# A change to a kernel

A Trainium2 kernel in raw Bass. Each change is traced through the code before it is run; then its result is given, and at the end why.

## The inputs

From the reference program:

~~~python
D_MODEL = 1024
BATCH = 1
SEQ = 512
DEPTH = 1
GRID_W = 64
CTX_LEN = 256
MIX_WIDTH = D_MODEL
HG_WIDTH = MIX_WIDTH // 2
HG_HEADS = 4
HG_KDIM = 128
HG_KEYS = HG_HEADS * HG_KDIM
HG_VDIM = HG_WIDTH // HG_HEADS
SC_WIDTH = MIX_WIDTH - HG_WIDTH
CONV_W = 3
CHUNK = 32
N_EXPERTS = 16
EC_CAPACITY = 2
EXPERT_DFF = 2 * D_MODEL
N_MOD = 6
EPS = 1e-6
IN_COLS = 3 * HG_KEYS + 2 * HG_WIDTH + 3 * SC_WIDTH
D_MIX = D_MODEL
HEAD_DIM = 64
RWKV_HEADS = 6
D_RWKV = RWKV_HEADS * HEAD_DIM
DECAY_LORA = 64
AAA_LORA = 64
GATE_LORA = 128
RWKV_LNX_EPS = 64e-5
MOBA_HEADS = 6
D_MOBA = MOBA_HEADS * HEAD_DIM
MOBA_BLOCK = 256
MOBA_TOPK = 3
MOBA_QCHUNK = 32
GMLP_GROUPS = 4
D_GMLP = GMLP_GROUPS * HEAD_DIM
GMLP_CHUNK = 128
D_FF = ((8 * D_MODEL // 3 + 255) // 256) * 256
NORM_EPS = 1e-6
A_COLS = 3 * D_RWKV + DECAY_LORA + AAA_LORA + GATE_LORA
B_COLS = 3 * D_MOBA
C_COLS = 2 * D_GMLP
D_IN = A_COLS + B_COLS + C_COLS
_first_inputs = second_inputs
_narrow_inputs = second_inputs
def setup_inputs(seed=0):
    out = dict(first_inputs(seed))
    for name, value in second_inputs(seed + 1).items():
        if name != "x":
            out[name + "_2"] = value
    for name, value in third_inputs(seed + 2).items():
        if name != "x":
            out[name + "_3"] = value
    return out
def setup_inputs(seed=0):
    import zlib
    import numpy as np
    out = dict(_drawn_inputs(seed))
    spreads = {}
    factors = {}
    for name, (base, spread) in spreads.items():
        noise = np.random.default_rng([zlib.crc32(name.encode()), seed]).standard_normal(out[name].shape)
        drawn = base * np.exp(spread * noise) if base else spread * noise
        out[name] = jnp.asarray(drawn.astype(out[name].dtype))
    for name, factor in factors.items():
        out[name] = (out[name] * factor).astype(out[name].dtype)
    return out
~~~

## The kernel

This version passes the check below. Parts that the changes do not touch are left out, as marked.

~~~python
from contextlib import ExitStack
import numpy as np
import concourse.bass as bass
from concourse import mybir
F32 = mybir.dt.float32
U32 = mybir.dt.uint32
I32 = mybir.dt.int32
ALU = mybir.AluOpType
ACT = mybir.ActivationFunctionType
AX = mybir.AxisListType
P = 128
D = 1024
T = 512
TC = 256
KD = D // P
TT = T // P
# ... lines 17 to 32 left out
RING = 3
EXP_CHUNKS = 3 * D * DFF1 // (P * P * WT)
PRODUCTS = [
# ... lines 36 to 40 left out
    ("win2", 24, 8, 4),
# ... lines 42 to 44 left out
    ("ffin2", 2 * NFF2, 8, 4),
# ... lines 46 to 52 left out
    ("ff1_3", 32, 8, 4),
# ... lines 54 to 88 left out
class Semaphores:
# ... lines 90 to 95 left out
    def next(self, reader, name, step=1):
        self.seen[reader, name] = self.seen.get((reader, name), 0) + step
        return self.seen[reader, name]
def three_blocks(nc, x_in, ctx_in, vec_in, const_in, levels_in, pos_in, w_in, out):
    with ExitStack() as stack:
        S = Semaphores(nc, stack)
        sb = lambda name, shape, dt=F32: stack.enter_context(nc.sbuf_tensor(name, shape, dt))
        ring = sb("ring", [P, RING, WT, P])
        X = sb("X", [P, KD, T])
        H = sb("H", [P, KD, T])
        A = sb("A", [P, ARENA, T])
# ... lines 107 to 148 left out
        def weight_tile(name, n, wide=1):
            g = CHUNK0[name] + n // WT
            if n % WT == 0:
                nc.tensor.wait_ge(S[f"loaded{g % RING}"], 16 * (g // RING + 1))
            v = ring[:, g % RING, n % WT:n % WT + wide, :]
# ... lines 154 to 167 left out
        def products_loop(name, moving, rounds, f0=0, k_tiles=8):
            per = WT // k_tiles
            assert (RING * per) % 4 == 0 and f0 % per == 0
            with nc.tensor.Fori(0, rounds) as i:
                for s in range(RING):
                    g = CHUNK0[name] + f0 // per + s
                    nc.tensor.wait_ge(S[f"loaded{g % RING}"], i * 16 + 16 * (g // RING + 1))
                    for j in range(per):
                        f = f0 + s * per + j
                        b = (BANK0[name] + f) % 4
                        nc.tensor.wait_ge(S[f"drained{b}"], i * (RING * per // 4) + bank_uses(name, f))
                        for k in range(k_tiles):
                            mm = nc.tensor.matmul(PS[:, b, :], ring[:, g % RING, j * k_tiles + k, :], moving(k),
# ... lines 181 to 184 left out
        def first_products(pe, name, raw, sums, norm_at=4):
            base = S.next("pe", "raw", 8) - 8
            banks = [open_bank(name, f) for f in range(4)]
            for k in range(8):
                pe.wait_ge(S["raw"], base + k + 1)
                for f in range(4):
                    mm = nc.tensor.matmul(banks[f], weight_tile(name, 8 * f + k), raw(k), start=k == 0, stop=k == 7)
# ... lines 192 to 195 left out
                if k == norm_at:
                    for n, tile in enumerate(sums):
                        pe.wait_ge(S["sumsq"], S.next("pe", "sumsq"))
                        nc.tensor.matmul(PS[:, 5 + n, :], mean, tile, start=True, stop=True).then_inc(S["mean"], 1)
        def other_products(name, moving, nf):
            rounds = (nf - 4) // (RING * WT // 8)
            f0 = 4 + rounds * (RING * WT // 8)
# ... lines 203 to 210 left out
        for _name, _pairs, _t, _s0, _s1, _pu in (("win2", 10, 32, 40, 44, 48), ("ffin2", 20, 32, 40, 44, 48),
                                                 ("ff1_3", 14, 40, 48, 36, 32)):
            quarter = lambda n: A[:, n:n + 2, :].rearrange("p a t -> p (a t)").rearrange("p (k t) -> p k t", t=TC)
            sums = lambda n: [A[:, n + j, :].rearrange("p (a b) -> p a b", b=P) for j in range(4)]
            part = lambda n: A[:, _pu + n // 2, n % 2 * TC:(n % 2 + 1) * TC]
            FAST[_name] = (at, _pairs, [quarter(_t + 2 * j) for j in range(4)], (sums(_s0), sums(_s1)),
# ... lines 217 to 219 left out
        def pair_weights(name, p):
            g = CHUNK0[name] + 1 + p // 2
            return g, blocks(ring[:, g % RING, 16 * (p % 2):16 * (p % 2) + 16, :].rearrange("q a b -> q a b"))
        def pair_bank(p, n):
            return PS[:, 4 * ((p + 1) % 2) + n, 0:TC]
        def fast_products(pe, name):
            u0, pairs, (T1, T2, T3, T4), S_, _ = FAST[name]
            base_t, base_h = S.next("pe", "tsum", 4) - 4, S.next("pe", "h_ready", 8) - 8
            for p in range(pairs):
                u = u0 + p
                g, (A11, A12, A21, A22) = pair_weights(name, p)
                S1, S2, S3, S4 = S_[p % 2]
                if p % 2 == 0:
                    pe.wait_ge(S[f"loaded{g % RING}"], 16 * (g // RING + 1))
                if p == 0:
                    pe.wait_ge(S["h_ready"], base_h + 4)
                if p == 1:
                    all_drained(pe, name, 4)
                if p >= 2:
                    pe.wait_ge(S["c11"], u - 1)
                def product(n, w, x, more=False):
                    for k in range(4):
                        mm = nc.tensor.matmul(pair_bank(p, n), w[:, k, :], x[:, k, :], start=k == 0 and not more,
                                              stop=k == 3, skip_group_check=more)
                        if n == k == 0 and not more and p % 2 == 0:
                            mm.then_inc(S["chunk_used"], 1)
                    mm.then_inc(S["quarter"], 1)
                product(0, A11, HQ[0][0])
                if p == 0:
                    pe.wait_ge(S["tsum"], base_t + 2)
                pe.wait_ge(S["wsum"], 3 * u + 2)
                product(1, S2, T2)
                if p == 0:
                    pe.wait_ge(S["tsum"], base_t + 3)
                if p >= 2:
                    pe.wait_ge(S["c21"], u - 1)
                product(2, S3, T3)
                if p >= 2:
                    pe.wait_ge(S["c12"], u - 1)
                product(3, S1, T1)
                if p == 0:
                    pe.wait_ge(S["h_ready"], base_h + 8)
                pe.wait_ge(S["p1"], u + 1)
                product(0, A12, HQ[1][0], True)
                pe.wait_ge(S["wsum"], 3 * u + 3)
                pe.wait_ge(S["c22"], u + 1)
                product(3, S4, HQ[1][1], True)
                if p == 0:
                    pe.wait_ge(S["tsum"], base_t + 4)
                product(2, A22, T4, True)
        def fast_inputs_dve(dve, name):
            T1, T2, T3, T4 = FAST[name][2]
            tt = nc.vector.tensor_tensor
            base = S.next("dve", "tsum", 4) - 4
            dve.wait_ge(S["h_ready"], S.next("dve", "h_ready", 0))
            tt(T1, HQ[0][1], HQ[0][0], ALU.subtract).then_inc(S["tsum"], 1)
            dve.wait_ge(S["tsum"], base + 1)
            tt(T2, HQ[1][1], T1, ALU.subtract).then_inc(S["tsum"], 1)
# ... lines 278 to 301 stand in the diff
            u = u0 + p
            act.wait_ge(S["quarter"], 7 * u + 1)
            nc.scalar.activation(p1, pair_bank(p, 0), ACT.Copy).then_inc(S["p1"], 1)
            act.wait_ge(S["quarter"], 7 * u + 5)
            nc.scalar.activation(dst[:, 0:TC], pair_bank(p, 0), func).then_inc(S["c11"], 1)
        def fast_out_dve(dve, name, p, one, two):
            u0, _, _, _, (p1, u2, u3) = FAST[name]
            u = u0 + p
            tt = nc.vector.tensor_tensor
            if u:
                dve.wait_ge(S["c21"], u)
# ... lines 313 to 326 stand in the diff
            tt(two[:, 0:TC], pair_bank(p, 2), u2, ALU.add).then_inc(S["c21"], 1)
        def fast_end(name):
            return FAST[name][0] + FAST[name][1]
        def link(eng, engine, ins):
            ins.then_inc(S[f"{engine}_step"], 1)
            eng.wait_ge(S[f"{engine}_step"], S.next(engine, f"{engine}_step"))
        def norm_squares(act, src, sq, n):
            for k in range(n):
                nc.scalar.activation(sq(k), src(k), ACT.Square).then_inc(S["squared"], 1)
        def norm_sum(pe, sq, n, bank, stat=None):
            for k in range(n):
                pe.wait_ge(S["squared"], S.next("pe", "squared"))
                mm = nc.tensor.matmul(bank, ones if stat is None else stat, sq(k), start=k == 0, stop=k == n - 1)
            mm.then_inc(S["summed"], 1)
        def norm_power(act, bank, r, width, eps_col=None, scale=None):
            act.wait_ge(S["summed"], S.next("act", "summed"))
            link(act, "act", nc.scalar.activation(r, bank, ACT.Ln, bias=eps if eps_col is None else eps_col,
                                                  scale=1.0 / width))
            nc.scalar.activation(r, r, ACT.Exp, scale=-0.5).then_inc(S["rstd"], 1)
        a = lambda n: A[:, n, :]
        Q, GB, ZF, I1, G1, GC, V1 = 0, 4, 8, 16, 20, 24, 28
        CZ = A[:, 32:38, :].rearrange("p a t -> p (a t)")
        HC = A[:, 38:42, :].rearrange("p a t -> p (a t)").rearrange("p (k t) -> p k t", t=TC)
        CX = A[:, 42:46, :].rearrange("p a t -> p (a t)").rearrange("p (k t) -> p k t", t=TC)
        MROW = lambda n: A[:, n // 2, (n % 2) * 2 * P:(n % 2 + 1) * 2 * P]
        RX, RC = a(46), A[:, 47, 0:TC]
        WIN1 = [(f, w) for f in ORDER1 for w in ((0, 1) if 4 <= f < 16 else (0,))]
        on_act = lambda f: f < 12 or 16 <= f < 20
        dest1 = lambda f: f + 4 if 4 <= f < 20 else f - 16 if 20 <= f < 24 else f
        CST = a(39), a(40)
        cstate = lambda h, d: CST[d][:, h * P:(h + 1) * P]
        CF = A[:, 24:28, :].rearrange("p a t -> p (a t)")
        CL = A[:, 28:32, :].rearrange("p a t -> p (a t)")
        CKEY = CZ[:, 0:8 * TC]
        CVAL = CZ[:, 8 * TC:12 * TC]
        def first_sync(sp):
            sp.dma_start(vec[:, :], vec_in).then_inc(S["inputs"], 16)
            sp.dma_start(con[:, :], const_in).then_inc(S["inputs"], 16)
            sp.dma_start(X[:, :, :], x_in).then_inc(S["inputs"], 16)
            sp.dma_start(CX, ctx_in).then_inc(S["inputs"], 16)
            for g in range(RING):
                sp.dma_start(ring[:, g, :, :], w_in[g].rearrange("p (a b) -> p a b", b=P)).then_inc(S[f"loaded{g}"], 16)
            def refill(g, begun):
                sp.wait_ge(S["chunk_used"], begun)
                sp.dma_start(ring[:, g % RING, :, :], w_in[g].rearrange("p (a b) -> p a b", b=P)
                             ).then_inc(S[f"loaded{g % RING}"], 16)
            def refill_loop(first, rounds, begun):
                with sp.Fori(0, rounds) as i:
                    for s in range(RING):
                        slot = (first + s) % RING
                        sp.wait_ge(S["chunk_used"], i * RING + (begun + s))
                        sp.dma_start(ring[:, slot, :, :], w_in[i * RING + (first + s)].rearrange("p (a b) -> p a b", b=P)
                                     ).then_inc(S[f"loaded{slot}"], 16)
            before = EXP_END // RING
            refill_loop(RING, before, 2)
            for g in range((before + 1) * RING, EXP_END + RING):
                refill(g, g - RING + 2)
            after = (NCHUNKS - EXP_END - RING) // RING
            refill_loop(EXP_END + RING, after, EXP_END + 3)
            for g in range(EXP_END + RING + after * RING, NCHUNKS):
                refill(g, g - RING + 3)
# ... lines 388 to 609 left out
        def running_sums_dve(dve, u):
# ... lines 611 to 616 left out
            if u % 2 == 0:
                nc.vector.tensor_copy(CU, PR)
                link(dve, "dve", nc.vector.tensor_tensor(r(RE), tot, r(PR), ALU.subtract))
            else:
                link(dve, "dve", nc.vector.tensor_tensor(RE, PR, LF, ALU.subtract))
                link(dve, "dve", nc.vector.tensor_tensor(r(CU), tot, r(RE), ALU.subtract))
# ... lines 623 to 721 left out
        def experts_tensor(pe):
            pe.sem_inc(S["hid_turned"], 4)
            g0 = CHUNK0["experts"]
            with pe.Fori(0, EXPERTS // 2) as i:
                for b in range(2):
                    at = lambda per, n: i * (2 * per) + (b * per + n)
                    chunk = [12 * b]
                    def arrive():
# ... lines 730 to 733 left out
                        elif 12 <= n < 20:
# ... lines 735 to 737 left out
                        pe.wait_ge(S[f"loaded{g % RING}"], i * (24 // RING * 16) + 16 * (g // RING + 1))
                        chunk[0] += 1
                        return ring[:, g % RING, :, :]
# ... lines 741 to 892 left out
        def first_dve(dve):
            dve.wait_ge(S["inputs"], 64)
            nc.vector.tensor_tensor(LBD, vcol("lb", 0, 8), vcol("lb", 8, 8), ALU.subtract).then_inc(S["lb_diff"], 1)
# ... lines 896 to 940 left out
            for b in range(8):
                if b < 4:
                    link(dve, "dve", nc.vector.tensor_copy(DUMMYC, c(CF, b)[:, TC - 1:TC]))
                    v = nc.vector.tensor_scalar(c(CF, b), c(CF, b), DUMMYC, -1.0, ALU.subtract, ALU.mult)
                else:
                    v = nc.vector.tensor_tensor(c(CF, b), c(CF, b), c(CL, b), ALU.subtract)
# ... lines 947 to 973 left out
            nc.vector.tensor_tensor(AFF, lg, wide(0), ALU.subtract).then_inc(S["rmax"], 1)
# ... lines 975 to 998 left out
                                    ccol("tok", 0, TT).unsqueeze(2).to_broadcast([P, TT, 2 * CAP]), ALU.is_equal
                                    ).then_inc(S["pick"], 1)
            nc.vector.memset(IDX[:, 2 * T:2 * T + 2 * CAP], -1.0)
            nc.vector.memset(PUT, 0.0).then_inc(S["put"], 1)
            nc.vector.memset(YS, 0.0).then_inc(S["y_out"], 1)
            for half in range(2):
                v = nc.vector.tensor_copy(IDX[:, half * T:(half + 1) * T], PS[:, 4 + half, :])
            link(dve, "dve", v)
            experts_dve(dve)
            nc.vector.tensor_tensor(GAIN12, vcol("norm_final", 0, 8), vcol("pre_mix", 0, 8), ALU.mult
                                    ).then_inc(S["gain12"], 1)
            for k in range(8):
                combined_dve(dve, k, EXPERTS // 2, 6)
            dve.wait_ge(S["comb_out"], 4 * EXPERTS + 8)
        DUMMYC = small[:, 252:253]
        R2 = a(52)
        LEVELS = con[:, COFF["blk_le"][0]:COFF["blk_le"][0] + 2 * INV_LEVELS * P]
        level = lambda n, turned: LEVELS[:, (turned * INV_LEVELS + n) * P:(turned * INV_LEVELS + n + 1) * P]
        as_tiles = lambda v: v.rearrange("p (a b) -> p a b", b=P)
        def pre_norm_act(act, gain, raw):
            for k in range(8):
                act.wait_ge(S["x_new"], S.next("act", "x_new"))
                nc.scalar.activation(raw(k), X[:, k, :], ACT.Identity, scale=vcol(gain, k)).then_inc(S["raw"], 1)
                nc.scalar.activation(H[:, k, :], X[:, k, :], ACT.Square).then_inc(S["xsq"], 1)
            power_act(act)
        def normed_input(pe):
            base, waited = S.next("pe", "h_ready", 8) - 8, set()
            def tile(k):
                if k not in waited:
                    pe.wait_ge(S["h_ready"], base + k + 1)
                    waited.add(k)
                return H[:, k, :]
            return tile
        def square_sum_dve(dve, sq, each):
            base = S.next("dve", "xsq", 8 * each) - 8 * each
            add = lambda to, of: nc.vector.tensor_tensor(sq(to), sq(to), sq(of), ALU.add)
            for k in range(0, 8, 2):
                dve.wait_ge(S["xsq"], base + each * (k + 2))
                v = add(k, k + 1)
            link(dve, "dve", v)
            add(0, 2)
            link(dve, "dve", add(4, 6))
            add(0, 4).then_inc(S["sumsq"], 1)
        def power_act(act):
            nc.scalar.preload_act_table(ACT.Ln)
# ... lines 1044 to 1054 stand in the diff
            S.next("dve", "h_ready", 8)
        def first_out_dve(dve, name, f, dst):
            bank, done = product_ready(dve, name, f)
            return nc.vector.tensor_tensor(dst, bank, R2, ALU.mult).then_inc(done, 1)
        def post_norm_tensor(pe, sq):
            pe.wait_ge(S["msum"], S.next("pe", "msum"))
            nc.tensor.matmul(PS[:, 5, :], mean, sq(0), start=True, stop=False)
            pe.wait_ge(S["msq"], S.next("pe", "msq", 8))
            nc.tensor.matmul(PS[:, 5, :], mean, sq(7), start=False, stop=True).then_inc(S["mean"], 1)
        def post_norm_dve(dve, name, gain, sq):
            for k in range(8):
                bank, done = product_ready(dve, name, k)
                dve.wait_ge(S["msq"], S.next("dve", "msq"))
                nc.vector.tensor_copy(H[:, k, :], bank).then_inc(done, 1)
                if 0 < k < 6:
                    link(dve, "dve", nc.vector.tensor_tensor(sq(0), sq(0), sq(k), ALU.add))
                elif k == 6:
                    nc.vector.tensor_tensor(sq(0), sq(0), sq(k), ALU.add).then_inc(S["msum"], 1)
            drained(dve, name, 7)
            dve.wait_ge(S["rstd"], S.next("dve", "rstd"))
            for k in range(9):
                if k < 8:
                    nc.vector.scalar_tensor_tensor(H[:, k, :], H[:, k, :], vcol(gain, k), R2, ALU.mult, ALU.mult
                                                   ).then_inc(S["scaled"], 1)
                if k:
                    dve.wait_ge(S["scaled"], S.next("dve", "scaled"))
                    nc.vector.tensor_tensor(X[:, k - 1, :], X[:, k - 1, :], H[:, k - 1, :], ALU.add
                                            ).then_inc(S["x_new"], 1)
        def post_norm_act(act, name, sq):
            for k in range(8):
                bank, _ = product_ready(act, name, k)
                nc.scalar.activation(sq(k), bank, ACT.Square).then_inc(S["msq"], 1)
            power_act(act)
        def block1_norms_act(act):
            act.wait_ge(S["gain12"], 1)
            for k in range(8):
                act.wait_ge(S["comb_out"], 4 * EXPERTS + k + 1)
                nc.scalar.activation(RAW(k), X[:, k, :], ACT.Identity, scale=GAIN12[:, k:k + 1]).then_inc(S["raw"], 1)
                nc.scalar.activation(H[:, k, :], X[:, k, :], ACT.Square).then_inc(S["xsq"], 1)
                nc.scalar.activation(a(32 + k), X[:, k, :], ACT.Square, scale=vcol("norm_final", k)).then_inc(S["xsq"], 1)
            S.next("act", "x_new", 8)
            nc.scalar.preload_act_table(ACT.Ln)
            act.wait_ge(S["mean"], S.next("act", "mean", 2))
            nc.scalar.activation(R2, PS[:, 6, :], ACT.Ln, bias=ccol("eps", 3))
            link(act, "act", nc.scalar.activation(a(50), PS[:, 5, :], ACT.Ln, bias=eps))
            nc.scalar.activation(R2, R2, ACT.Exp, scale=-0.5).then_inc(S["rstd"], 1)
            nc.scalar.activation(a(50), a(50), ACT.Exp, scale=-0.5).then_inc(S["rstd"], 1)
        def block1_norms_dve(dve):
            base = S.next("dve", "xsq", 16) - 16
            add = lambda t: nc.vector.tensor_tensor(t[0], t[0], t[1], ALU.add)
            one, two = lambda j, k: (H[:, j, :], H[:, k, :]), lambda j, k: (a(32 + j), a(32 + k))
            for k in range(0, 8, 2):
                dve.wait_ge(S["xsq"], base + 2 * k + 4)
                add(one(k, k + 1))
                v = add(two(k, k + 1))
            link(dve, "dve", v)
            add(one(0, 2))
            add(two(0, 2))
            add(one(4, 6))
            link(dve, "dve", add(two(4, 6)))
            link(dve, "dve", add(two(0, 4)))
# ... lines 1116 to 1123 stand in the diff
            S.next("dve", "h_ready", 8 + 3)
        def block1_out_dve(dve, k):
            if k == 0:
                dve.wait_ge(S["rstd"], S.next("dve", "rstd"))
            nc.vector.scalar_tensor_tensor(X[:, k, :], X[:, k, :], vcol("norm_final", k), a(50), ALU.mult, ALU.mult
                                           ).then_inc(S["x_new"], 1)
        RAW = lambda k: a(24 + k)
        RAW3 = lambda k: a(32 + k)
        PROB = A[:, 24:28, :]
        PT_ = (A[:, 28:32, :], A[:, 32:36, :])
        AMX, ANM, ASUM, AREC = (small[:, 256 + 32 * j:288 + 32 * j] for j in range(4))
        def attention_tensor(pe, h0, heads, parts, v_tok, rows):
            u0 = TT * h0
            def score(h, qt):
                n = (qt + 1) * P
                both = parts(h)
                for j, (q, k) in enumerate(both):
                    mm = nc.tensor.matmul(PS[:, qt, 0:n], q[:, qt * P:n], k[:, 0:n], start=j == 0, stop=j == len(both) - 1)
                mm.then_inc(S["att_scores"], 1)
            for qt in range(TT):
                score(0, qt)
            for h in range(heads):
                for qt in range(TT):
                    u = TT * h + qt
                    pe.wait_ge(S["att_probs"], u0 + u + 1)
                    if u >= 2:
                        pe.wait_ge(S["att_turned"], u0 + u - 1)
                    for kt in range(qt + 1):
                        mm = nc.tensor.transpose(PS[:, 4 + u % 2, kt * P:(kt + 1) * P], PROB[:, qt, kt * P:(kt + 1) * P], ident)
                    mm.then_inc(S["att_turn"], 1)
                    if h + 1 < heads:
                        score(h + 1, qt)
                pe.wait_ge(S["att_turned"], u0 + TT * h + TT)
                if h >= 2:
                    pe.wait_ge(S["att_heads"], h0 + h - 1)
                o = PS[rows(h), 6 + h % 2, :]
                for kt in range(TT):
                    mm = nc.tensor.matmul(o[:, kt * P:], v_tok(h, kt), PT_[h % 2][:, kt, kt * P:], start=kt == 0, stop=True,
                                          skip_group_check=kt > 0)
                mm.then_inc(S["att_out"], 1)
        def attention_act(act, h0, heads, scale, dest, rows):
            units, u0 = TT * heads, TT * h0
            def turned(u):
                h, qt = u // TT, u % TT
                act.wait_ge(S["att_turn"], u0 + u + 1)
# ... lines 1169 to 1175 left out
            for u in range(units):
                n = (u % TT + 1) * P
                act.wait_ge(S["att_max"], u0 + u + 1)
# ... lines 1179 to 1186 left out
        def attention_dve(dve, h0, heads, scale):
            u0 = TT * h0
            def normalise(u):
                dve.wait_ge(S["att_exp"], u0 + u + 1)
# ... lines 1191 to 1194 left out
            for u in range(TT * heads):
                qt = u % TT
                dve.wait_ge(S["att_scores"], u0 + u + 1)
# ... lines 1198 to 1212 left out
        def second_tensor(pe):
            first_products(pe, "win2", RAW, (H[:, 0, :], a(32)))
            fast_products(pe, "win2")
            pe.wait_ge(S["c11"], fast_end("win2"))
            pe.wait_ge(S["c21"], fast_end("win2"))
# ... lines 1218 to 1243 left out
            post_norm_tensor(pe, RAW)
            first_products(pe, "ffin2", RAW, (H[:, 0, :],))
            fast_products(pe, "ffin2")
            pe.wait_ge(S["hid2"], NFF2)
            products("ffout2", range(8), NFF2, lambda k: a(k))
            post_norm_tensor(pe, RAW)
        def second_act(act):
            block1_norms_act(act)
            for p in range(10):
                f = 4 + 2 * p
                fast_first_act(act, "win2", p, a(f), ACT.Gelu_apprx_tanh if f >= 20 else ACT.Copy)
                if f >= 20:
                    act.wait_ge(S["c21"], FAST["win2"][0] + p + 1)
# ... lines 1257 to 1268 left out
                nc.scalar.activation(MVTOK[:, :, j * P:(j + 1) * P], as_tiles(PS[:, 1 + j, :]), ACT.Copy
                                     ).then_inc(S["m_vtok"], 1)
            attention_act(act, 0, HEADS2, 64 ** -0.5, lambda h: A[half64(h), MQ + h // 2, :], half64)
            rwkv_act(act)
            post_norm_act(act, "wout2", RAW)
            pre_norm_act(act, "pre_ffn", RAW)
            for j in range(2):
                drained(act, "ffin2", 2 * j)
                nc.scalar.activation(a(22 + j), a(22 + j), ACT.Silu).then_inc(S["gated"], 1)
            u0 = FAST["ffin2"][0]
            for p in range(20):
                g = a(22 + p % 2)
                act.wait_ge(S["hid2"], p + 1)
                fast_first_act(act, "ffin2", p, g, ACT.Silu)
                act.wait_ge(S["c12"], u0 + p + 1)
                nc.scalar.activation(g[:, TC:], g[:, TC:], ACT.Silu).then_inc(S["gated"], 1)
            post_norm_act(act, "ffout2", RAW)
        def second_dve(dve):
            block1_norms_dve(dve)
            fast_inputs_dve(dve, "win2")
            for f in range(4):
                first_out_dve(dve, "win2", f, a(f))
            for p in range(10):
                fast_out_dve(dve, "win2", p, a(4 + 2 * p), a(5 + 2 * p))
                if p < 8:
                    block1_out_dve(dve, p)
            dve.wait_ge(S["c11"], fast_end("win2"))
            dve.wait_ge(S["quarter"], 7 * fast_end("win2"))
            dve.wait_ge(S["gelu"], 4)
            nc.vector.tensor_tensor(as_tiles(WS), as_tiles(vcol("ws", 0, 512)),
                                    ccol("le", 0, P).unsqueeze(1).to_broadcast([P, 4, P]), ALU.mult)
            dve.wait_ge(S["g_mean"], 1)
            for j in range(2):
                nc.vector.scalar_tensor_tensor(a(MG + j), PS[:, 4, :], -1.0 / (2 * P), a(MG + j), ALU.mult, ALU.add
                                               ).then_inc(S["g_centre"], 1)
            dve.wait_ge(S["rstd"], S.next("dve", "rstd"))
            for j in range(2):
                link(dve, "dve", nc.vector.scalar_tensor_tensor(a(MG + j), a(MG + j), vcol("ln_g", j), a(44), ALU.mult, ALU.mult))
                v = nc.vector.tensor_scalar(a(MG + j), a(MG + j), vcol("ln_b", j), None, ALU.add)
            v.then_inc(S["g_norm"], 1)
            dve.wait_ge(S["g_mix"], 1)
            for j in range(2):
                link(dve, "dve", nc.vector.tensor_tensor(as_tiles(GSQ[j]), as_tiles(PS[:, 4 + j, :]),
                                                         vcol("bs", j * P, P).unsqueeze(1).to_broadcast([P, TT, P]), ALU.add))
                nc.vector.tensor_tensor(a(MU + j), a(MU + j), GSQ[j], ALU.mult).then_inc(S["g_out"], 1)
# ... lines 1314 to 1320 stand in the diff
                first_out_dve(dve, "ffin2", 2 * j + 1, a(j))
            drained(dve, "ffin2", 3)
            for j in range(2):
                dve.wait_ge(S["gated"], j + 1)
                nc.vector.tensor_tensor(a(j), a(j), a(22 + j), ALU.mult).then_inc(S["hid2"], 1)
            def gated(p):
                dve.wait_ge(S["gated"], p + 3)
                dve.wait_ge(S["c21"], FAST["ffin2"][0] + p + 1)
                nc.vector.tensor_tensor(a(2 + p), a(2 + p), a(22 + p % 2), ALU.mult).then_inc(S["hid2"], 1)
            for p in range(20):
                fast_out_dve(dve, "ffin2", p, a(22 + p % 2), a(2 + p))
                if p:
                    gated(p - 1)
# ... lines 1334 to 1341 stand in the diff
        EX = ((37, 38, 39), (40, 41, 42), (43, 44, 45))
        BI, KX = (46, 47, 48), (KT2, KT2 + 1, KT2 + 2)
        KR = [A[:, 14 + 2 * p:16 + 2 * p, :].rearrange("p a t -> p (a t)").rearrange("p (c q t) -> p c q t", c=4, q=2)
              for p in range(3)]
        SC2 = [A[:, 22 + 4 * h:26 + 4 * h, :].rearrange("p c (q t) -> p c q t", q=4) for h in range(6)]
        tok384 = lambda v: v.rearrange("p a t -> p (a t)").rearrange("p (c i) -> p c i", c=4)
        TOK2 = (tok384(A[:, 49:52, :]), tok384(H[:, 0:3, :]), tok384(H[:, 3:6, :]))
        YI = (H[:, 6, :], H[:, 7, :], a(52))
        WU = (a(46)[:, 0:384], a(47)[:, 0:384])
        STATE = a(48)[:, 0:192].rearrange("p (a i) -> p a i", a=3)
        LM = small[:, 384:396].rearrange("p (a c) -> p a c", a=3)
        LE = small[:, 396:408].rearrange("p (a c) -> p a c", a=3)
        SCL = small[:, 408:420].rearrange("p (a c) -> p a c", a=3)
        def rwkv_tensor(pe):
            pe.wait_ge(S["lora_in"], 2)
            for f in range(6):
                bank = open_bank("lora2", f)
                rows = slice(0, 64) if f < 3 else slice(64, 128)
                nc.tensor.matmul(bank, vec[rows, VOFF["w2a2"][0] + f % 3 * P:VOFF["w2a2"][0] + (f % 3 + 1) * P],
                                 A[rows, LO, :], start=True, stop=True).then_inc(S["product"], 1)
            for p in range(3):
                pe.wait_ge(S["squared"], S.next("pe", "squared"))
                nc.tensor.matmul(PS[:, 4 + p, :], ones64, a(31 + p), start=True, stop=True).then_inc(S["kk_sum"], 1)
            n = 0
            for p in range(3):
                pe.wait_ge(S["prep"], p + 1)
                for src in (VT2 + p, BI[p], KX[p]):
                    if n == 0:
                        pe.wait_ge(S["kk_max"], 3)
                    if n >= 2:
                        pe.wait_ge(S["tok"], n - 1)
                    for c in range(4):
                        mm = nc.tensor.transpose(PS[:, 4 + n % 2, c * P:(c + 1) * P], a(src)[:, c * P:(c + 1) * P], ident)
                    mm.then_inc(S["tok_turn"], 1)
                    n += 1
            all_drained(pe, "lora2", 6)
            for h in range(6):
                rows, p = half64(h), h // 2
                for c in range(4):
                    m = 4 * h + c
                    if m >= 4:
                        pe.wait_ge(S["within_out"], m - 3)
                    s = slice(c * P, (c + 1) * P)
                    rhs = KR[p][rows, c, :, :].rearrange("p q t -> p (q t)")
                    nc.tensor.matmul(PS[:, m % 4, 0:256], a(BI[p])[rows, s], rhs, start=True, stop=True)
# ... lines 1387 to 1505 left out
        def rwkv_dve(dve):
            tmp = (a(22), a(23))
            for j in range(11):
                cur, t = a(j), tmp[j % 2]
                nc.vector.tensor_tensor(t[:, 1:], cur[:, :-1], cur[:, 1:], ALU.subtract)
# ... lines 1511 to 1521 left out
            for p in range(3):
# ... lines 1523 to 1528 left out
                link(dve, "dve", nc.vector.tensor_tensor(l, l, LM[:, p, :].unsqueeze(2).to_broadcast([P, 4, P]), ALU.subtract))
                nc.vector.tensor_tensor(a(SW[p]), a(LL[p]), a(SW[p]), ALU.subtract).then_inc(S["logs"], 1)
            link(dve, "dve", nc.vector.tensor_tensor(SCL, LE, LM, ALU.subtract))
            nc.vector.tensor_tensor(SCL[:, :, 0:3], SCL[:, :, 0:3], LM[:, :, 1:4], ALU.add).then_inc(S["scl_in"], 1)
            for p in range(3):
# ... lines 1534 to 1537 left out
                link(dve, "dve", nc.vector.tensor_scalar(a(31), b, 1.0, vcol("k_a", p), ALU.subtract, ALU.mult))
# ... lines 1539 to 1622 left out
        def third_tensor(pe):
            first_products(pe, "win3a", RAW, (H[:, 0, :],))
# ... lines 1625 to 1660 left out
            post_norm_tensor(pe, RAW)
            first_products(pe, "ff1_3", RAW3, (H[:, 0, :],))
            fast_products(pe, "ff1_3")
            pe.wait_ge(S["hidden3"], NFF3)
            products("ff2_3", range(8), NFF3, lambda k: a(k))
            post_norm_tensor(pe, RAW3)
        def third_act(act):
            pre_norm_act(act, "mix_pre3", RAW)
# ... lines 1669 to 1698 left out
            post_norm_act(act, "wout3", RAW)
            pre_norm_act(act, "mlp_pre3", RAW3)
            for p in range(14):
                fast_first_act(act, "ff1_3", p, a(4 + 2 * p), ACT.Copy)
            post_norm_act(act, "ff2_3", RAW3)
# ... lines 1704 to 1708 left out
        def third_dve(dve):
            pre_norm_dve(dve, RAW)
# ... lines 1711 to 1715 left out
            for dst, shift in ((SIN, 0.0), (COS, 0.25)):
                link(dve, "dve", nc.vector.tensor_scalar(a(NUM), a(ANG), 1 / (2 * np.pi), shift, ALU.mult, ALU.add))
                link(dve, "dve", nc.vector.tensor_scalar(a(NUM), a(NUM), ROUND, ROUND, ALU.add, ALU.subtract))
# ... lines 1719 to 1731 left out
                if f % 2:
                    bank, done = product_ready(dve, "uqkv3", f)
                    nc.vector.tensor_copy(third_uqkv(f), bank).then_inc(done, 1)
            for j in range(5):
                t = a(KROPE if j == 4 else QR + j)
                dve.wait_ge(S["swapped"], max(j, 1))
                link(dve, "dve", nc.vector.tensor_tensor(a(NUM), PS[:, (4, 5, 6, 7, 0)[j], :], a(SIN), ALU.mult))
                link(dve, "dve", nc.vector.tensor_tensor(t, t, a(COS), ALU.mult))
                nc.vector.tensor_tensor(t, t, a(NUM), ALU.add).then_inc(S["roped"], 1)
                dve.wait_ge(S["roped"], j + 1)
            attention_dve(dve, HEADS2, HEADS3, 192 ** -0.5)
            for k0 in range(0, 8, 2):
                for k in (k0, k0 + 1):
                    drained(dve, "win3b", 6 + k)
                    link(dve, "dve", nc.vector.tensor_tensor(a(GLU_A + k), a(GLU_A + k), a(GLU_B + k), ALU.mult))
                for tap in reversed(range(TAPS3)):
                    s = TAPS3 - 1 - tap
                    for k in (k0, k0 + 1):
                        u, y, w = a(GLU_A + k), a(GLU_B + k), vcol("conv3", k * TAPS3 + tap)
                        if s == 0:
                            v = nc.vector.tensor_scalar(y, u, w, vcol("conv_b", k), ALU.mult, ALU.add)
                        else:
                            n = k0 // 2 * 2 * (TAPS3 - 1) + 2 * s + (k - k0) - 1
                            dve.wait_ge(S["tap"], n)
                            v = nc.vector.scalar_tensor_tensor(y[:, s:], u[:, :T - s], w, y[:, s:], ALU.mult, ALU.add)
                        if s < TAPS3 - 1:
                            v.then_inc(S["tap"], 1)
                        else:
                            v.then_inc(S["conv"], 1)
            dve.wait_ge(S["conv_mean"], 1)
            for k in range(8):
                nc.vector.scalar_tensor_tensor(a(GLU_B + k), PS[:, 4, :], -1.0 / D, a(GLU_B + k), ALU.mult, ALU.add
                                               ).then_inc(S["conv_centre"], 1)
            all_drained(dve, "win3b", 30)
            for k in range(8):
                v = nc.vector.tensor_tensor(a(GA3 + k), a(GA3 + k), a(YA + k), ALU.mult)
            link(dve, "dve", v)
            dve.wait_ge(S["rstd"], S.next("dve", "rstd"))
            for k in range(8):
                nc.vector.scalar_tensor_tensor(a(GLU_B + k), a(GLU_B + k), vcol("ln3_g", k), R2, ALU.mult, ALU.mult
                                               ).then_inc(S["conv_norm"], 1)
            for k in range(8):
                bank, done = product_ready(dve, "pw3", k)
                nc.vector.scalar_tensor_tensor(a(GC3 + k), bank, vcol("b_pw2", k), a(GC3 + k), ALU.add, ALU.mult
                                               ).then_inc(done, 1)
# ... lines 1777 to 1783 stand in the diff
                nc.vector.scalar_tensor_tensor(a(f), bank, 0.0, R2, ALU.max, ALU.mult).then_inc(done, 1)
            for f in range(4):
                drained(dve, "ff1_3", f)
                nc.vector.tensor_tensor(a(f), a(f), a(f), ALU.mult).then_inc(S["hidden3"], 1)
            def squared_relu(p):
                dve.wait_ge(S["c11"], FAST["ff1_3"][0] + p + 1)
                dve.wait_ge(S["c21"], FAST["ff1_3"][0] + p + 1)
                for f in (4 + 2 * p, 5 + 2 * p):
                    nc.vector.scalar_tensor_tensor(a(f), a(f), 0.0, a(f), ALU.max, ALU.mult).then_inc(S["hidden3"], 1)
            for p in range(14):
                fast_out_dve(dve, "ff1_3", p, a(4 + 2 * p), a(5 + 2 * p))
                if p:
                    squared_relu(p - 1)
            squared_relu(13)
            post_norm_dve(dve, "ff2_3", "mlp_post3", RAW3)
# ... lines 1799 to 1804 stand in the diff
            first_sync(sp)
            for j in range(4):
                sp.wait_ge(S["x_new"], 32 + 2 * j + 2)
                sp.dma_start(out[:, 2 * j:2 * j + 2, :], X[:, 2 * j:2 * j + 2, :]).then_inc(S["stored"], 16)
            sp.wait_ge(S["stored"], 64)
        @block.tensor
        def _(pe):
            first_tensor(pe)
            second_tensor(pe)
            third_tensor(pe)
        @block.scalar
        def _(act):
            first_act(act)
            second_act(act)
            third_act(act)
        @block.vector
        def _(dve):
            first_dve(dve)
            second_dve(dve)
            third_dve(dve)
        @block.gpsimd
        def _(pool):
            second_pool(pool)
            third_pool(pool)
def columns(v):
    return np.ascontiguousarray(v.reshape(-1, P).T)
def tiles_fk(w):
    k, f = w.shape
    return w.reshape(k // P, P, f // P, P).transpose(1, 2, 0, 3).reshape(P, -1)
def chunks(*laid):
    a = np.concatenate(laid, axis=1) if len(laid) > 1 else laid[0]
    n = -(-a.shape[1] // (WT * P))
    if a.shape[1] < n * WT * P:
        a = np.concatenate([a, np.zeros((P, n * WT * P - a.shape[1]), a.dtype)], axis=1)
    return a.reshape(P, n, WT * P).transpose(1, 0, 2)
def weight_stream(i):
    w_in = i["w_in"][0].reshape(D, -1, P)[:, ORDER1].reshape(D, -1)
    ada = i["w_ada"][0].reshape(KD, P, 12, T).transpose(2, 1, 0, 3).reshape(12, P, WT * P)
    out = [ada, chunks(tiles_fk(w_in)), chunks(tiles_fk(i["w_out"][0]))]
    for e in range(EXPERTS):
        wide = lambda w: w.reshape(2, 4, P, DFF1 // T, T).transpose(3, 0, 2, 1, 4)
        gate_up = np.stack([wide(i["w_gate"][0, e]), wide(i["w_up"][0, e])], axis=4)
        down = i["w_down"][0, e].reshape(4, 4, P, D).transpose(0, 2, 1, 3).reshape(4, P, WT * P)
        out += [gate_up.reshape(8, P, WT * P), down]
    f = i["w_ffn_in_2"][0]
    half = f.shape[1] // 2
    pairs = np.stack([f[:, :half].reshape(D, NFF2, P), f[:, half:].reshape(D, NFF2, P)], axis=2).reshape(D, -1)
    out += [chunks(tiles_fk(i["w_in_2"][0])), chunks(tiles_fk(i["w_out_2"][0])), chunks(tiles_fk(pairs)),
# ... lines 1853 to 1937 left out
~~~

## The check

Each version is built for the chip and then run in the instruction-level simulator with its race detector on. The run must end, and the outputs must be finite and agree with the reference within bounds. A version can fail by a data race, a semaphore race, a deadlock, NaN or inf, wrong values, a read of memory that it has not written, or a refusal by the build. The simulator fills memory that was never written with NaN and refuses most reads of bytes that still belong to an earlier tile.

## Change 1, to the kernel above

~~~diff
--- before.py
+++ after.py
@@ -278,24 +278,20 @@
             tt(T3, HQ[1][1], HQ[0][1], ALU.subtract).then_inc(S["tsum"], 1)
             dve.wait_ge(S["tsum"], base + 2)
             tt(T4, HQ[1][0], T2, ALU.subtract).then_inc(S["tsum"], 1)
-        def fast_weights_dve(dve, name, p, step):
+        def fast_weights_pool(pool, name):
             u0, pairs, _, S_, _ = FAST[name]
-            if p >= pairs:
-                return
-            u = u0 + p
-            g, (A11, A12, A21, A22) = pair_weights(name, p)
-            S1, S2, S3, S4 = S_[p % 2]
-            tt = nc.vector.tensor_tensor
-            if step == 0:
-                dve.wait_ge(S[f"loaded{g % RING}"], 16 * (g // RING + 1))
+            tt = nc.gpsimd.tensor_tensor
+            for p in range(pairs):
+                u = u0 + p
+                g, (A11, A12, A21, A22) = pair_weights(name, p)
+                S1, S2, S3, S4 = S_[p % 2]
+                pool.wait_ge(S[f"loaded{g % RING}"], 16 * (g // RING + 1))
                 if p >= 2:
-                    dve.wait_ge(S["quarter"], 7 * (u - 1))
+                    pool.wait_ge(S["quarter"], 7 * (u - 1))
+                link(pool, "pool", tt(S1, A21, A22, ALU.add))
+                tt(S2, S1, A11, ALU.subtract).then_inc(S["wsum"], 1)
                 tt(S3, A11, A21, ALU.subtract).then_inc(S["wsum"], 1)
-                link(dve, "dve", tt(S1, A21, A22, ALU.add))
-            elif step == 1:
-                tt(S2, S1, A11, ALU.subtract).then_inc(S["wsum"], 1)
-            else:
-                dve.wait_ge(S["wsum"], 3 * u + 2)
+                pool.wait_ge(S["wsum"], 3 * u + 1)
                 tt(S4, A12, S2, ALU.subtract).then_inc(S["wsum"], 1)
         def fast_first_act(act, name, p, dst, func):
             u0, _, _, _, (p1, _, _) = FAST[name]
@@ -313,14 +309,11 @@
             dve.wait_ge(S["p1"], u + 1)
             dve.wait_ge(S["quarter"], 7 * u + 2)
             link(dve, "dve", tt(u2, pair_bank(p, 1), p1, ALU.add))
-            fast_weights_dve(dve, name, p + 1, 0)
             dve.wait_ge(S["quarter"], 7 * u + 3)
             tt(u3, pair_bank(p, 2), u2, ALU.add).then_inc(S["u3"], 1)
-            fast_weights_dve(dve, name, p + 1, 1)
             dve.wait_ge(S["quarter"], 7 * u + 4)
             dve.wait_ge(S["u3"], u + 1)
             tt(two[:, TC:], pair_bank(p, 3), u3, ALU.add).then_inc(S["c22"], 1)
-            fast_weights_dve(dve, name, p + 1, 2)
             dve.wait_ge(S["quarter"], 7 * u + 6)
             tt(one[:, TC:], pair_bank(p, 3), u2, ALU.add).then_inc(S["c12"], 1)
             dve.wait_ge(S["quarter"], 7 * u + 7)
@@ -1044,11 +1037,8 @@
             act.wait_ge(S["mean"], S.next("act", "mean"))
             link(act, "act", nc.scalar.activation(R2, PS[:, 5, :], ACT.Ln, bias=eps))
             nc.scalar.activation(R2, R2, ACT.Exp, scale=-0.5).then_inc(S["rstd"], 1)
-        def pre_norm_dve(dve, raw, fast=None):
+        def pre_norm_dve(dve, raw):
             square_sum_dve(dve, lambda k: H[:, k, :], 1)
-            if fast:
-                for step in range(3):
-                    fast_weights_dve(dve, fast, 0, step)
             dve.wait_ge(S["rstd"], S.next("dve", "rstd"))
             for k in range(8):
                 nc.vector.tensor_tensor(H[:, k, :], raw(k), R2, ALU.mult).then_inc(S["h_ready"], 1)
@@ -1116,8 +1106,6 @@
             add(one(0, 4)).then_inc(S["sumsq"], 1)
             dve.wait_ge(S["sumsq"], S.next("dve", "sumsq"))
             nc.vector.scalar_tensor_tensor(a(32), H[:, 0, :], eps, a(32), ALU.mult, ALU.add).then_inc(S["sumsq"], 1)
-            for step in range(3):
-                fast_weights_dve(dve, "win2", 0, step)
             dve.wait_ge(S["rstd"], S.next("dve", "rstd"))
             for k in range(8):
                 nc.vector.tensor_tensor(H[:, k, :], RAW(k), R2, ALU.mult).then_inc(S["h_ready"], 1)
@@ -1314,7 +1302,7 @@
             attention_dve(dve, 0, HEADS2, 64 ** -0.5)
             rwkv_dve(dve)
             post_norm_dve(dve, "wout2", "post_mix", RAW)
-            pre_norm_dve(dve, RAW, "ffin2")
+            pre_norm_dve(dve, RAW)
             fast_inputs_dve(dve, "ffin2")
             for j in range(2):
                 first_out_dve(dve, "ffin2", 2 * j, a(22 + j))
@@ -1334,8 +1322,12 @@
             gated(19)
             post_norm_dve(dve, "ffout2", "post_ffn", RAW)
         def second_pool(pool):
+            pool.wait_ge(S["sumsq"], 2)
+            fast_weights_pool(pool, "win2")
             pool.wait_ge(S["x_new"], 8)
             pool.dma_start(LEVELS, levels_in).then_inc(S["levels"], 16)
+            pool.wait_ge(S["sumsq"], 3)
+            fast_weights_pool(pool, "ffin2")
         C = float(np.exp(-0.5))
         MID, END = P // 2 - 1, P - 1
         SW, LL, KK = (22, 23, 24), (25, 26, 27), (28, 29, 30)
@@ -1777,7 +1769,7 @@
                 drained(dve, "pw3", k)
                 nc.vector.tensor_tensor(a(GC3 + k), a(GC3 + k), a(GA3 + k), ALU.add).then_inc(S["merged"], 1)
             post_norm_dve(dve, "wout3", "mix_post3", RAW)
-            pre_norm_dve(dve, RAW3, "ff1_3")
+            pre_norm_dve(dve, RAW3)
             fast_inputs_dve(dve, "ff1_3")
             for f in range(4):
                 bank, done = product_ready(dve, "ff1_3", f)
@@ -1799,6 +1791,8 @@
         def third_pool(pool):
             pool.wait_ge(S["x_new"], 24)
             pool.dma_start(a(COS).bitcast(I32), pos_in.partition_broadcast(P)).then_inc(S["positions"], 16)
+            pool.wait_ge(S["sumsq"], 5)
+            fast_weights_pool(pool, "ff1_3")
         block = stack.enter_context(nc.Block())
         @block.sync
         def _(sp):
~~~

### Trace

1. The diff, in order.
   - `fast_weights_dve(…, p, step)` becomes `fast_weights_pool(pool, name)`: the same four sums, now on GpSimd and looped over all pairs. It touches ring, S_[0], S_[1], `loaded*`, `quarter`, `wsum` and a new `pool_step`. S2 is now issued before S3, and S4 waits for 3u+1 instead of 3u+2.
   - `fast_out_dve` loses its three calls for pair p+1.
   - `pre_norm_dve` loses `fast` and the pair 0 sums.
   - `block1_norms_dve` loses the pair 0 sums of win2.
   - `second_dve` calls `pre_norm_dve(dve, RAW)` without "ffin2".
   - `second_pool` waits `sumsq` 2, runs win2, does the levels DMA, waits `sumsq` 3, runs ffin2.
   - `third_dve` drops "ff1_3"; `third_pool` waits `sumsq` 5 after the positions DMA, then runs ff1_3.

2. Operands. `nc.gpsimd.tensor_tensor` reads ring and arena tiles, all in SBUF; no PSUM operand appears. The products stay on the Pool's own partitions, so no Q7 core reads another core's rows. The definition behind `S["pool_step"]` lies in the omitted lines 90 to 95; the printed uses index S by f-strings such as `f"{engine}_step"`. This does not decide anything here.

3. Counts of `wsum`. At u=0: S1 completes through `link`, S2 gives 1, S3 gives 2, `pool.wait_ge(S["wsum"], 1)`, S4 gives 3. PE waits 3u+2 = 2 before `product(1, S2, T2)` and then uses S3 and S1; S2 and S3 are done at 2, and S1 was done before S2. PE waits 3 before `product(3, S4, …)`. At u=5 the values are 16, 17, 18 against waits 16, 17, 18. Could S3's increment meet the wait 3u+1 in place of S2's? Each Q7 core takes its share of N+1 only after its share of N, and an instruction completes when all eight cores have finished, so S2 completes no later than S3. The reordering closes.

4. Reuse of S_ within one product. S_[p%2] is rewritten at pair p after `pool.wait_ge(S["quarter"], 7 * (u - 1))`. Each pair yields seven `quarter` increments: products 0, 1, 2, 3, 0, 3, 2. For u=2 the wait is 7, every product of u=0. For win2's last pair, u=9, it is 56, all of u=0 to 7. PE is finished with the buffer, so this closes. For p=0 and p=1 there is no wait other than `loaded`.

5. Ring reuse. Could SP refill a chunk that Pool still reads? `chunk_used` moves at the first product of an even pair, and PE has then passed `wait_ge(S["wsum"], 3*u+3)` for both pairs of the previous chunk. Pool's reads of it are complete by that wait.

6. The `sumsq` thresholds. `block1_norms_dve` increments twice: `add(one(0, 4))` gives 1 and the `scalar_tensor_tensor` into a(32) gives 2. Each `square_sum_dve` adds one: ffin2 makes 3, the mix_pre3 norm makes 4, the mlp_pre3 norm makes 5. The waits 2, 3, 5 match these printed increments. The omitted first block could add others, but DVE itself waits `S.next("dve", "sumsq")` at that place, and its norm uses `summed`. The thresholds close on the printed lines.

7. Deadlock. Pool finishes win2 before issuing the levels DMA. Its needs are `sumsq`, `loaded`, `quarter` and its own `pool_step` and `wsum`, and PE's fast loop needs `loaded`, `wsum`, `tsum`, `h_ready`, `p1`, `c11`, `c12`, `c21`, `c22` and drains, none of which comes from the levels DMA. The omitted users of `levels` are not seen, but block 2's inverse levels belong to rwkv work after win2. No cycle is visible. DVE's removed work fed only PE.

8. Now pairs 0 and 1 run ahead: previously pair 1's sums were issued inside `fast_out_dve` of pair 0; now they follow pair 0 directly after the `sumsq` wait. What lives in S_[1] at that time?
   For win2, the table row is ("win2", 10, 32, 40, 44, 48): S_[0] is a(40..43), S_[1] is a(44..47). At `sumsq` 2 the norm tiles are H, a(32..39), RAW = a(24..31), a(50) and R2 = a(52). No overlap. ACT had waited `comb_out` up to 4*EXPERTS+8 before its squares, so the expert tail precedes `sumsq` 2.

9. For ffin2 the row has the same arena offsets: S_[1] = a(44..47). RAW is a(24..31), the first outputs go to a(22), a(23), a(0), a(1), and T1..T4 occupy a(32..39). The `wout2` products drained before X was updated, and X preceded the squares behind `sumsq` 3. No overlap is found.

10. For ff1_3 the row is ("ff1_3", 14, 40, 48, 36, 32): T at a(40..47), S_[0] = a(48..51), S_[1] = a(36..39), p1/u2/u3 at a(32) and a(33). Here `sums(_s1)` gives S1=a(36), S2=a(37), S3=a(38), S4=a(39). This block uses `RAW3 = lambda k: a(32 + k)`, so RAW3(4..7) is exactly a(36..39).
    Writer of those bytes: ACT, `nc.scalar.activation(raw(k), X[:, k, :], …)`. Readers: PE in `first_products(pe, "ff1_3", RAW3, …)`, matmuls with `raw(k)` for k=4..7; and DVE in `pre_norm_dve(dve, RAW3)`, `tensor_tensor(H[:, k, :], raw(k), R2, ALU.mult)`.

11. Is Pool's pair 1 ordered after those reads? Pool's conditions are `sumsq` ≥ 5, then `loaded` for pair 0, then `loaded` for pair 1. `sumsq` 5 comes from `add(0, 4).then_inc(S["sumsq"], 1)`, which precedes `dve.wait_ge(S["rstd"], …)` and all eight DVE reads of RAW3. PE itself needs that `sumsq` at `k == norm_at` = 4, before its matmuls with raw(5), raw(6), raw(7). So the threshold precedes the reads.

12. Could `loaded` order it? Both pairs use g = CHUNK0+1 + p//2 = CHUNK0+1. Its refill is gated by `chunk_used`, which can show at most that an earlier chunk, or the chunk of the first products, was begun; `first_products` takes tiles 0 to 31, all in chunk CHUNK0. Even the latest such event does not cover the DVE reads, which come after `rstd`. `quarter` is waited only for `p >= 2`. Nothing else in Pool's loop waits on PE or DVE: `pool_step` and `wsum` are Pool's own.

13. The old order held because DVE issued pair 1's step 0 in `fast_out_dve` p=0, after its wait in `fast_inputs_dve` for the `h_ready` counts of its own H writes and after `wait_ge(S["quarter"], 7*u+2)`, by which point PE had left the first products. That block and its position were removed together with the ordering. The result is Pool writing a(36), a(37), … while DVE's H multiplications and PE's tail of first products read them, unordered. Pair 0's S_[0] at a(48..51) has no such overlap with RAW3.

14. Weighing. Counts, ring reuse, buffer reuse for p ≥ 2 and the first two products hold. In ff1_3, pair 1's S1..S4 writes overlap RAW3(4..7) with no wait between, on every schedule. Wrong values could follow as a consequence, but a detector of unordered accesses meets the write/read pair first. The forecast is a data race on a(36..39) in the third block.

Verdict before the run: it fails with a data race (chance of passing: 4 in 100).

### Result

The version failed with a data race.

~~~text
RaceCondition: Single-core race (core 0)
WRITE(A) without proper synchronization with prior op READ(A) which is PE instruction #6105, but this WRITE is only synchronized with PE instructions through #6085.
Prior Instruction I-5671 :  PE Matmult out=[dt.float32@PS_set+1024:[[4096, 128], [1, 512]]] in=[dt.float32@A_set+18432:[[27136, 128], [1, 512]], dt.float32@ring_set+3584:[[12288, 128], [1, 128]]] start_tensor_calc=False stop_tensor_calc=False tile_size=(128, 128) tile_position=(0, 0) 
Current Instruction I-12130 :  PL TensorTensor wait:S[loaded1]>=1392 out=[dt.float32@A_set+18432:[[27136, 128], [1, 512]]] in=[dt.float32@ring_set+7168:[[12288, 128], [1, 512]], dt.float32@ring_set+7680:[[12288, 128], [1, 512]]] op=AluOpType.add  update:S[pool_step]++1
~~~

## Trying a fix

Step 10, with 11 to 13, found this: A_set+18432 is a(36), RAW3(4). I-12130 is pair 1's S1 sum; its wait, loaded1 at 1392, belongs to Pool. I-5671 is the k=4, f=3 matmul. Pair 1 needs an order after the PE and DVE reads alike.

~~~diff
--- before.py
+++ after.py
@@ -287,4 +287,6 @@
                 S1, S2, S3, S4 = S_[p % 2]
                 pool.wait_ge(S[f"loaded{g % RING}"], 16 * (g // RING + 1))
+                if p == 1:
+                    pool.wait_ge(S["quarter"], 7 * u0 + 5)
                 if p >= 2:
                     pool.wait_ge(S["quarter"], 7 * (u - 1))
~~~

The fifth `quarter` of pair 0 comes after `first_products` in PE order and after PE's wait for `base_h + 8`, so both kinds of RAW3 reads are finished. Pair 0 up to there needs only pair 0's `wsum`, so no cycle arises, and the later thresholds still grow. The wait also applies to win2 and ffin2, harmlessly. A second conflict hidden behind the first, for instance over a(48..51) after left-out code, remains the main risk. Chance of passing: 88 in 100.

The patched version passed the check.

The run confirms that the reported race is gone and that no deadlock or second fault hid behind it; the patched version was not run on a chip. The patch cures the fault but orders more than needed: `7 * u0 + 2` would suffice by the code, since PE's `tsum` wait before that product already follows DVE's reads, and win2 and ffin2 show no such overlap on the printed lines. Pool's pair 1 sums give up their overlap with pair 0's first five products in all three of win2, ffin2 and ff1_3.

## Why change 1 failed

The deciding rule, that a write must be ordered after the earlier reads of its bytes, comes from the message. The Trainium skill's architecture page says that engines synchronize only through semaphores, so a chip could be harmed too (not run). Before the change, DVE's wait for its own `h_ready` counts in `fast_inputs_dve` put pair 1's sums behind its reads of RAW3, and its `quarter` wait in `fast_out_dve` put them behind PE's.

The trace in hindsight. Steps 10, 12 and 13 hold and, with step 11's finding that `sumsq` 5 does not wait for the reads, decided it. Step 11's last sentence is too broad: the reported matmul reads raw(4), stands before PE's `sumsq` wait, and is unordered with the increment, so the threshold need not precede that read. The DVE side, reading the same tiles after `rstd`, follows from the code but is not named by any message. The doubt in step 2 about `pool_step` is settled, since the message shows it in use. Steps 7, 8 and 9 rested partly on left-out users of `levels` and of the arena; the patched version supports step 7 and the placement of pair 0, in the simulator only. Its added wait also holds back pair 1 in win2 and ffin2, so for pair 1 there the only support from a run is that the failing run's one report lies in the third block. Step 10's place for u3 also rests on left-out lines. No second fault was named.

To carry over. When scratch-writing work moves to another engine's queue, list every earlier reader and writer of each scratch tile under all its names, and check that the first use of each buffer in the rotation, not only its reuse, is ordered after them.
